# A change to a kernel

A Trainium2 kernel in raw Bass. Each change is traced through the code before it is run; then its result is given, and at the end why.

## The inputs

From the reference program:

~~~python
D_MODEL = 1024
BATCH = 1
SEQ = 256
DEPTH = 1
MEM_LEN = 256
RMS_EPS = 1e-6
NEG_INF = -1e30
FORCE = 1e6
POOL_WINDOWS = (2, 4, 8, 16)
POOL_GROUPS = len(POOL_WINDOWS)
POOL_GROUP_DIM = D_MODEL // 8
POOL_WIDTH = POOL_GROUPS * POOL_GROUP_DIM
NSA_HEADS = 16
NSA_KV_HEADS = 4
NSA_GROUP = NSA_HEADS // NSA_KV_HEADS
HEAD_DIM = 64
NSA_WIDTH = NSA_HEADS * HEAD_DIM
KV_WIDTH = NSA_KV_HEADS * HEAD_DIM
CMP_LEN = 32
CMP_STRIDE = 16
SEL_BLOCK = 64
N_SELECT = 16
WINDOW = 512
NSA_Q_BLOCK = 64
X_HEADS = 4
X_HEAD_DIM = 128
X_WIDTH = X_HEADS * X_HEAD_DIM
N_BUCKETS = 32
MAX_DISTANCE = 128
PEER_HEADS = 8
N_KEYS = 128
N_EXPERTS = N_KEYS * N_KEYS
PEER_QDIM = 256
PEER_HALF = PEER_QDIM // 2
PEER_TOPK = 16
PEER_TOKEN_BLOCK = 128
N_BRANCHES = 3
IN_WIDTHS = (POOL_WIDTH, NSA_WIDTH, 6 * KV_WIDTH, 3 * NSA_HEADS, X_WIDTH, N_BRANCHES * D_MODEL)
IN_SPLITS = tuple(int(s) for s in np.cumsum(IN_WIDTHS)[:-1])
D_IN = int(sum(IN_WIDTHS))
DEPTH_2 = 2
CHUNK = 64
Q_BLOCK = 128
def setup_inputs(seed=0):
    out = dict(first_inputs(seed))
    for name, value in second_inputs(seed + 1).items():
        if name != "x":
            out[name + "_2"] = value
    return out
def setup_inputs(seed=0):
    import zlib
    import numpy as np
    out = dict(_drawn_inputs(seed))
    spreads = {}
    factors = {'pe_k': 64.0,
     'g_mem': 8.0,
     'g_ffn': 5.171,
     'mix_norm_2': 2.75,
     'mla_q_norm_2': 8.0,
     'mla_kv_norm_2': 4.76,
     'ple_norm_2': 21.655}
    for name, (base, spread) in spreads.items():
        noise = np.random.default_rng([zlib.crc32(name.encode()), seed]).standard_normal(out[name].shape)
        drawn = base * np.exp(spread * noise) if base else spread * noise
        out[name] = __import__('jax').numpy.asarray(drawn.astype(out[name].dtype))
    for name, factor in factors.items():
        out[name] = (out[name] * factor).astype(out[name].dtype)
    return out
~~~

## The kernel

This version passes the check below. Parts that the changes do not touch are left out, as marked.

~~~python
import math
from contextlib import ExitStack
import concourse.bass as bass
from concourse import mybir
ALU = mybir.AluOpType
ACT = mybir.ActivationFunctionType
F32 = mybir.dt.float32
U32 = mybir.dt.uint32
F32R = mybir.dt.float32r
I32 = mybir.dt.int32
AX_X = mybir.AxisListType.X
P = 128
# ... lines 13 to 17 left out
NSA_HEADS, NSA_GROUPS, HEAD = 16, 4, 64
# ... lines 19 to 21 left out
CMP_SLOT = 32
# ... lines 23 to 46 left out
RING = 4
PANEL = FC * P
# ... lines 49 to 54 left out
        self.weight, self.rows, self.cols, self.width, self.act = weight, rows, cols, width, act
        self.first = 0
        self.split = None
        self.split_first = 0
class Step:
    def __init__(self, first, j, turn, per):
        self.j, self.turn, self.per, self.origin = j, turn, per, first
        self.slot = (first + j) % RING
        self.uses = (first + j) // RING + turn
        self.number = first + j + (turn * RING if per else 0)
    def at(self, f):
        if not self.per:
            return f(self.j)
        return f(self.j) + self.turn * (f(self.j + RING) - f(self.j))
def panels_of(eng, job, body, ahead=0):
    turns = (job.panels - ahead) // RING
    done = 0
    if turns >= 2 and job.first >= RING:
        with eng.Fori(0, turns) as i:
            for j in range(RING):
                body(Step(job.first, j, i, True))
        done = turns * RING
    for j in range(done, job.panels):
        body(Step(job.first, j, 0, False))
def over_partitions(row, n):
    return bass.AP(row.tensor, row.offset, [[0, n], [1, row.shape[-1]]])
def build(nc, a, out, onehot, inv_freq):
    ctx = ExitStack()
    with ctx:
# ... lines 84 to 86 left out
        def sem(name):
            if name not in sems:
                sems[name] = ctx.enter_context(nc.semaphore(name))
            return sems[name]
# ... lines 91 to 94 left out
        ring = sb("ring", [P, RING, PANEL])
# ... lines 96 to 185 left out
        which = part(2 * P).rearrange("p (s n) -> p s n", s=2)
# ... lines 187 to 196 left out
        w_high = parts_at("w_high", [2, PANEL], 0)
        h_high = parts_at("h_high", [FC, T], 2 * PANEL)
        h_low = parts_at("h_low", [FC, T], 2 * PANEL + FC * T)
        w_low = parts_at("w_low", [RING, PANEL], 0, ring_byte)
# ... lines 201 to 215 left out
        q2T = part(2048).rearrange("p (c t) -> p c t", c=8)
        qrT = part(2048).rearrange("p (c t) -> p c t", c=8)
        k2T = part(2048).rearrange("p (c t) -> p c t", c=8)
        v2 = part(2048).rearrange("p (t d) -> p t d", t=2)
# ... lines 220 to 245 left out
        def job(name, panels, kind, weight, cols, width, act, chunks=DC):
            return Job(name, panels, kind, lambda j: wv(weight), lambda j: chunks, cols, width, lambda j: act)
# ... lines 248 to 263 left out
        def ffn_jobs(i, s):
# ... lines 265 to 267 left out
            j1.split, j2.split = lambda j: (n_high, n_low), lambda j: (h_high, h_low)
            return [j1, j2]
        def ple_job(i):
            g, w = a["ple_w_gate_2"][i], a["ple_w_proj_2"][i]
            jb = Job(f"ple{i}", 8, "F", lambda j: wv(w if j % 2 else g), lambda j: 2 if j % 2 else DC,
                     lambda j: 256 * (j // 2), 256, None)
            jb.split = lambda j: (p_high[:, i], p_low[:, i]) if j % 2 else (n_high, n_low)
            return [jb]
        jobs += ffn_jobs(0, 0) + [
# ... lines 277 to 280 left out
            job("mla_o", 4, "F", a["mla_w_o_2"][0], lambda j: 256 * j, 256, nT),
        ] + ffn_jobs(0, 1) + ple_job(0) + ffn_jobs(1, 0) + [
            job("fq", 4, "F", a["fox_w_in_2"][0], lambda j: 256 * j, 256, nT),
            job("fk", 4, "F", a["fox_w_in_2"][0], lambda j: D + 256 * j, 256, nT),
            job("fv", 4, "T", a["fox_w_in_2"][0], lambda j: 2 * D + 256 * j, 256, nT),
            job("ff", 1, "T", a["fox_w_in_2"][0], lambda j: 3 * D, FOX_HEADS, nT),
            job("fox_o", 4, "F", a["fox_w_o_2"][0], lambda j: 256 * j, 256, nT),
        ] + ffn_jobs(1, 1) + ple_job(1)
        for j_ in jobs:
            if j_.name in ("mla_o", "fq", "fk", "fv", "ff", "fox_o"):
                j_.split = lambda j: (n_high, n_low)
        at = 0
        by_name = {}
        n_split = 0
        for j_ in jobs:
            j_.first, j_.split_first = at, n_split
            if j_.split:
                n_split += j_.panels
            at += j_.panels
            by_name[j_.name] = j_
        landed = [sem(f"landed{k}") for k in range(RING)]
        multiplied = sem("multiplied")
        emptied = [sem(f"emptied{k}") for k in range(RING)]
        high = sem("high")
        low = sem("low")
        def after(st, n):
# ... lines 307 to 320 stand in the diff
        def unit(lhs, rhs, scale, mask, width, v, outs, kind, extra=None):
            return dict(lhs=lhs, rhs=rhs, scale=scale, mask=mask, width=width, v=v, outs=outs, kind=kind, extra=extra)
        SEGS = {384: [(0, [(0, 0)]), (1, [(1, 0), (2, 1)])],
                512: [(0, [(0, 0), (1, 1)]), (1, [(2, 0), (3, 1)])]}
        def tok(ap, t):
            return ap[:, t * P:(t + 1) * P]
        nsa_units = []
        for b, (kT_, v_) in enumerate(((kselT, vsel), (kwinT, vwin))):
            for h in range(NSA_HEADS):
                g = h // HEADS_PER_GROUP
                lo = HEAD * (g % 2)
                nsa_units.append(unit(
                    [qT[lo:lo + HEAD, (g // 2) * 4 + h % 4, :]], [kT_[lo:lo + HEAD, g // 2, :]], 1.0, bias[:, h, :], 384,
# ... lines 334 to 339 left out
        mla_units = [unit([q2T[:, h, :], qrT[0:ROPE, h, :]], [k2T[:, h, :], krT[0:ROPE, :]], float(P + ROPE) ** -0.5,
                          chunked[:, :], 384, [v2[:, k, h * P:(h + 1) * P] for k in range(TT)],
                          [o2[:, t, h * P:(h + 1) * P] for t in range(TT)], "plain") for h in range(MLA_HEADS)]
        fox_units = [unit([q2T[:, h, :]], [k2T[:, h, :]], float(P) ** -0.5, ncum[:, h, :], 384,
                          [v2[:, k, h * P:(h + 1) * P] for k in range(TT)],
                          [o2[:, t, h * P:(h + 1) * P] for t in range(TT)], "fox", cumq[:, :, h]) for h in range(FOX_HEADS)]
        unit_base = {}
        n_ = 0
        for key, us in (("nsa", nsa_units), ("x", x_units), ("mla", mla_units), ("fox", fox_units)):
            unit_base[key] = (n_, us)
# ... lines 350 to 369 left out
        def norm(name, src, dst, gain, chunks, after_job=None):
            norms[name] = (len(norms), src, dst, GAIN_AT[gain[0]] + gain[1], chunks)
# ... lines 372 to 384 left out
        norm("ffn01", xT, nT, ("ffn_norm_2", 8), DC, "mla_o")
# ... lines 386 to 388 left out
        norm("ffn11", xT, nT, ("ffn_norm_2", 24), DC, "fox_o")
# ... lines 390 to 402 left out
        def _(sp):
            for jb in jobs:
                def load(st):
                    if not (isinstance(st.number, int) and st.number < RING):
                        sp.wait_ge(emptied[st.slot], st.uses)
                    c = jb.rows(st.j)
                    src = jb.weight(st.j)
                    cols = st.at(jb.cols)
                    src = src[:, :, bass.ds(cols, jb.width)] if st.per else src[:, :, cols:cols + jb.width]
                    dst = ring[:, st.slot, 0:c * jb.width].rearrange("p (c n) -> p c n", c=c)
                    sp.dma_start(dst, src).then_inc(landed[st.slot], 16)
                panels_of(sp, jb, load)
# ... lines 415 to 418 left out
        def _(pool):
# ... lines 420 to 437 left out
            for lo in (0, 2 * P):
                link(fill(causal[:, lo:lo + P], NEG, ALU.is_ge, 0, [[-1, P]], 1))
            for lo in (HEAD, 2 * P + HEAD):
                link(pool.memset(chunked[0:64, lo:lo + 64], NEG))
# ... lines 442 to 450 left out
            def early_squares(name):
                n = norms[name][0]
                e, after_job, width = early[name]
                total, one = squares[:, 0:width * T], squares[:, 512:512 + width * T]
                pool.wait_ge(normed, n)
                for g in range(DC // width - 1):
                    if after_job == "first":
                        pool.wait_ge(sem("first_chunk"), g + 1)
                    elif after_job.startswith("ple"):
                        pool.wait_ge(sem("sgate_free"), 2 + ple_pairs[after_job] + g + 1)
                    else:
                        no = by_name[after_job].first + g
                        pool.wait_ge(emptied[no % RING], no // RING + 1)
                    x_ = xT[:, g * width:(g + 1) * width, :].rearrange("p c t -> p (c t)")
# ... lines 465 to 471 left out
            for t in range(TT):
                for ph, rows in enumerate(("peer_u", "peer_v")):
                    src = a[rows][0]
# ... lines 475 to 499 left out
        def _(act):
# ... lines 501 to 519 left out
            def copy_out(dst, src):
                return act.activation(dst, src, ACT.Copy)
            def from_P(dst, cols=slice(0, 512), rows=slice(0, P), name="turned"):
                chP.take(act)
                copy_out(dst, psP[rows, cols]).then_inc(chP.free, 1)
            def quads(ap):
                return ap.rearrange("p (c t) -> p c t", c=4)
            def norm_root(name):
                n, src, dst, g, c = norms[name]
                if name in late:
                    act.wait_ge(src_ready, late.index(name) + 1)
                    act.activation(squares[:, 0:c * T].rearrange("p (c t) -> p c t", c=c)[:, :, P:T], src[:, 0:c, P:T],
                                   ACT.Square).then_inc(squared_s, 1)
                chP.take(act)
                if n > 0:
                    act.wait_ge(normed, n)
# ... lines 536 to 562 stand in the diff
                            act.wait_ge(chO.full, gu - LAG + 1)
                        chP.take(act)
                        copy_out(probT[:, gu % LAG, 0:w], psP[:, 0:w]).then_inc(chP.free, 1)
                        act.wait_ge(chP.free, chP.got)
                        act.sem_inc(probs_up, 1)
                    if s < n:
                        u, gu, w = us[s], base + s, us[s]["width"]
                        act.wait_ge(biased, gu + 1)
                        half = w - 2 * P
                        for t, (lo, hi) in enumerate(((0, half), (half, w))):
                            ins = act.activation(prob[:, gu % LAG, lo:hi], soft[:, gu % LAG, lo:hi], ACT.Exp,
# ... lines 574 to 576 left out
            def input_T(dst):
                for t in range(TT):
                    for h in range(2):
                        chP.take(act)
                        copy_out(dst[:, 4 * h:4 * h + 4, t * P:(t + 1) * P], quads(psP[:, :])).then_inc(chP.free, 1)
# ... lines 582 to 592 left out
            copy_out(table[0:NSA_HEADS, 0:T], psP[0:NSA_HEADS, 0:T]).then_inc(chP.free, 1)
# ... lines 594 to 597 left out
            def kv_out(st, bk):
                j = st.j
                if j < 2:
                    dst = (tokk, tokv)[j]
                    for par in range(2):
                        src = bk[64 * par:64 * par + 64, :].rearrange("p (c t) -> p c t", c=2)
                        copy_out(dst[0:64, par::2, :], src)
                        ins = copy_out(dst[64:128, par::2, 0:T - 1], src[:, :, 1:T])
                    return ins
                dst = (kselT, vsel, kwinT, vwin)[j - 2]
                return copy_out(dst, bk[:, :].rearrange("p (c t) -> p c t", c=2))
            empties("kv", kv_out)
# ... lines 610 to 616 left out
            def q_out(st, bk):
                g = st.j
                for par in range(2):
                    ins = act.activation(
                        qT[64 * (g % 2):64 * (g % 2) + 64, (g // 2) * 4 + par:(g // 2) * 4 + 4:2, :],
                        bk[64 * par:64 * par + 64, :].rearrange("p (c t) -> p c t", c=2), ACT.Copy, scale=HEAD ** -0.5)
                return ins
            empties("q", q_out)
            empties("gate_nsa", lambda st, bk: act.activation(
                gate_nsa, bk[:, :].rearrange("p (t n) -> p t n", t=TT)[:, :, 0:48], ACT.Sigmoid))
            def pairs(dst):
                return lambda st, bk: copy_out(dst[:, 2 * st.j:2 * st.j + 2, :], bk[:, :].rearrange("p (c t) -> p c t", c=2))
            def tokens(dst):
                return lambda st, bk: copy_out(dst[:, :, 256 * st.j:256 * st.j + 256], bk[:, :].rearrange("p (t n) -> p t n", t=2))
            empties("qx", pairs(qxT))
            empties("pool", pairs(uT))
            empties("kx", pairs(kxT))
            empties("vx", tokens(vx))
            chP.take(act)
            for par in range(2):
                ins = copy_out(kcT[64 * par:64 * par + 64, :, :],
                               psP[0:64, 0:4 * N_CMP].rearrange("p (g c) -> p g c", g=4)[:, par::2, :])
            ins.then_inc(chP.free, 1)
            chP.take(act)
            copy_out(vc, psP[:, 0:HEAD]).then_inc(chP.free, 1)
# ... lines 642 to 645 left out
            for t in range(TT):
                chP.take(act)
                copy_out(pcmpT[:, t], quads(psP[:, :])).then_inc(chP.free, 1)
# ... lines 649 to 652 left out
            def turn_back(dst, quarters, high_too=False):
                for t in range(TT):
                    for h in range(quarters):
                        chP.take(act)
                        if high_too:
                            copy_out(n_high[:, 4 * h:4 * h + 4, t * P:(t + 1) * P], quads(psP[:, :]))
                            turned_back.append(chP.got)
                        copy_out(dst[:, 4 * h:4 * h + 4, t * P:(t + 1) * P], quads(psP[:, :])).then_inc(chP.free, 1)
# ... lines 661 to 664 left out
            empties("merge", lambda st, bk: act.activation(
# ... lines 666 to 668 left out
            for j in range(PEER_HEADS):
                st = Step(by_name["peer_q"].first, j, 0, False)
                act.wait_ge(multiplied, st.number + 1)
                copy_out(qpT[:, 2 * j:2 * j + 2, :], bank[st.slot][:, :].rearrange("p (c t) -> p c t", c=2))\
                    .then_inc(emptied[st.slot], 1)
                if j == 1:
                    for q in range(4):
                        chP.take(act)
                        copy_out(subT[:, 4 * q:4 * q + 4, :], quads(psP[:, :])).then_inc(chP.free, 1)
                    act.wait_ge(chP.free, chP.got)
                    act.sem_inc(sem("sub_T"), 1)
                if j == 2:
                    for t in range(TT):
                        for h in range(2):
                            chP.take(act)
                            copy_out(hrow[:, t, 512 * h:512 * h + 512], psP[:, :]).then_inc(chP.free, 1)
                    act.wait_ge(chP.free, chP.got)
                    act.sem_inc(sem("hrow_T"), 1)
            for t in range(TT):
# ... lines 688 to 691 left out
                if t == 0:
                    act.wait_ge(sem("weights"), 1)
                    with act.Fori(0, SLOTS // GATHERS) as i:
                        for n, k in enumerate(BY_PE):
                            act.wait_ge(sem("pe_rows"), i * len(BY_PE) + (n + 1))
                            act.sem_inc(sem("act_turn"), 1)
                            copy_out(wcol[:, n:n + 1], wgt[:, 0, bass.ds(i * GATHERS + k, 1)]).then_inc(sem("wcol_ready"), 1)
                            act.wait_ge(sem("wcol_ready"), i * len(BY_PE) + (n + 1))
                            act.activation(diag[:, n, :], ident[:, :], ACT.Copy, scale=wcol[:, n:n + 1])\
                                .then_inc(sem("diagonal"), 1)
            norm_root("first")
            act.wait_ge(normed, norms["first"][0] + 1)
            for i in L:
                act.dma_start(p_in[:, i], a["p_2"][i, 0].rearrange("(t p) d -> p t d", p=P)).then_inc(sem("p_in"), 16)
            act.dma_start(posi[0:ROPE, :].bitcast(I32), over_partitions(a["positions_2"], ROPE)).then_inc(sem("pos_in"), 16)
# ... lines 707 to 721 stand in the diff
                    copy_out(n_high[:, 2 * q:2 * q + 2, :], nT[:, 2 * q:2 * q + 2, :]).then_inc(sem("n_high"), 1)
            def ffn_gates(i, s_):
                jb, jo = by_name[f"ffn_in{i}{s_}"], by_name[f"ffn_out{i}{s_}"]
                k0 = ffn_pairs[0]
                ffn_pairs[0] += FC // 2
                h0 = (2 * i + s_) * (FC // 2)
                def ahead(st):
                    high_ahead(jb, st)
                def one(st):
                    pair = k0 + (st.j // 2) + (st.turn * 2 if st.per else 0)
                    if st.j % 2 == 0:
                        act.wait_ge(sem("sgate_free"), pair + 1)
                        if st.per:
                            act.sem_inc(sem("act_turn"), 1)
                        act.wait_ge(multiplied, st.number + 1)
                        act.activation(sgate[:, (st.j // 2 + k0) % 2, :], bank[st.slot][:, :], ACT.Silu)\
                            .then_inc(emptied[st.slot], 1)
                        ahead(st)
                    else:
                        ahead(st)
                        act.wait_ge(sem("hidden_pair"), h0 + st.j // 2 + 1 + (st.turn * 2 if st.per else 0))
                        if st.per:
                            act.sem_inc(sem("act_turn"), 1)
                        at_ = st.at(lambda j: 2 * (j // 2))
                        dst = h_high[:, bass.ds(at_, 2), :] if st.per else h_high[:, at_:at_ + 2, :]
                        copy_out(dst, sgate[:, (st.j // 2 + k0) % 2, :].rearrange("p (c t) -> p c t", c=2))\
                            .then_inc(sem("h_high"), 1)
                panels_of(act, jb, one, ahead=2)
                high_of_each(jo.name)
            first_high("ffn_in00")
# ... lines 752 to 760 left out
            def swap(src):
                copy_out(rope_sw[0:32, :], src[32:64, :])
                return copy_out(rope_sw[32:64, :], src[0:32, :])
            act.wait_ge(sem("rope_go"), 1)
            swap(krT).then_inc(sem("swapped"), 1)
            def uq_out(st, bk):
                h = st.j
                act.wait_ge(sem("rope_go"), h + 2)
                copy_out(q2T[:, h, :], bk[:, 0:T])
                copy_out(rope_in[0:ROPE, :], bk[0:ROPE, T:2 * T])
                return swap(bk[:, T:2 * T])
            for h in range(MLA_HEADS):
                st = Step(by_name["uq"].first, h, 0, False)
                act.wait_ge(multiplied, st.number + 1)
                uq_out(st, bank[st.slot]).then_inc(emptied[st.slot], 1)
            for h in range(MLA_HEADS):
                st = Step(by_name["ukv"].first, h, 0, False)
                act.wait_ge(multiplied, st.number + 1)
# ... lines 779 to 785 stand in the diff
            act.wait_ge(chP.free, chP.got)
            for i in L:
                copy_out(p_high[:, i], pT[:, i]).then_inc(sem("p_high"), 1)
            attention("mla")
            turn_back(nT, 2, True)
            high_of_each("mla_o")
            norm_root("ffn01")
            norm_high("ffn01")
            ffn_gates(0, 1)
            def ple_gates(name):
                jb = by_name[name]
# ... lines 797 to 811 stand in the diff
            norm_high("ple0")
            ple_gates("ple0")
            norm_root("ffn10")
            norm_high("ffn10")
# ... lines 816 to 825 stand in the diff
            act.activation(ftmp[:, 2], ftmp[:, 2], ACT.Ln).then_inc(sem("fexp"), 1)
            attention("fox")
            turn_back(nT, 2, True)
            high_of_each("fox_o")
            norm_root("ffn11")
            norm_high("ffn11")
            ffn_gates(1, 1)
            norm_root("ple1")
# ... lines 834 to 836 left out
            for t in range(TT):
                for h in range(2):
                    chP.take(act)
                    copy_out(xrow[:, t, 512 * h:512 * h + 512], psP[:, :]).then_inc(sem("out_rows"), 1)
# ... lines 841 to 843 left out
        def _(pe):
            def products(name, ready=None, only=None, pairs_ready=None):
                jb = by_name[name]
                if ready is not None:
                    pe.wait_ge(*ready)
                def one(st):
                    if jb.split:
                        pe.wait_ge(low, split_no(jb, st) + 1)
                    else:
                        pe.wait_ge(landed[st.slot], st.uses * 16 + 16)
                    if not (isinstance(st.uses, int) and st.uses == 0):
# ... lines 855 to 862 stand in the diff
                        passes = ((ring[:, st.slot, 0:c * w].rearrange("p (c n) -> p c n", c=c), jb.act(st.j)),)
                    kind = jb.kind(st.j) if callable(jb.kind) else jb.kind
                    bk = bank[st.slot]
                    groups = []
                    if kind == "F":
                        for m in range(0, w, P):
                            mw = min(P, w - m)
                            o = (m // P) * T
                            groups.append((bk[0:mw, o:o + T], lambda wt, act_, k, m=m, mw=mw: (wt[:, k, m:m + mw], act_[:, k, :])))
                    else:
                        lo = 0
                        if kind == "FT":
                            groups.append((bk[:, 0:T], lambda wt, act_, k: (wt[:, k, 0:P], act_[:, k, :])))
                            lo = P
                        for t in range(TT):
                            o = T + t * P if kind == "FT" else t * T
                            groups.append((bk[:, o:o + w - lo],
                                           lambda wt, act_, k, t=t, lo=lo: (act_[:, k, t * P:(t + 1) * P], wt[:, k, lo:w])))
                    for n_, (dst, ops) in enumerate(groups):
                        for k in range(c):
                            if pairs_ready and st.j == 0 and n_ == 0 and k % 2 == 0:
                                pe.wait_ge(pairs_ready[0], pairs_ready[1] + k // 2 + 1)
                            for i_, (wt, act_) in enumerate(passes):
                                lhs, rhs = ops(wt, act_, k)
                                mm = pe.matmul(dst, lhs, rhs, start=(k == 0 and i_ == 0), stop=(k == c - 1 and i_ == len(passes) - 1))
                    mm.then_inc(multiplied, 1)
                if only is None:
                    panels_of(pe, jb, one)
                else:
                    for j in only:
                        one(Step(jb.first, j, 0, False))
            def all_left(name):
                last = by_name[name].first + by_name[name].panels
                for k in range(RING):
                    pe.wait_ge(emptied[k], (last - 1 - k) // RING + 1)
            def turn(pieces):
# ... lines 899 to 903 left out
            def norm_sum(name):
                n, src, dst, g, c = norms[name]
# ... lines 906 to 911 left out
                else:
                    e, after_job, width = early[name]
                    pe.wait_ge(early_sum, e + 1)
                    chP.claim(pe)
                    for k in range(width):
                        pe.matmul(psP[:, 0:T], ones[:, :], squares[:, k * T:(k + 1) * T], start=(k == 0), stop=False)
                    pe.wait_ge(squared_v, n + 1)
                    for k in range(width):
                        mm = pe.matmul(psP[:, 0:T], ones[:, :], squares[:, 1024 + k * T:1024 + (k + 1) * T], start=False,
                                       stop=(k == width - 1))
                mm.then_inc(chP.full, 1)
            def attention(key):
                base, us = unit_base[key]
                n = len(us)
                for s in range(n + LAG):
                    if s < n:
                        u = us[s]
                        ps = psS[chS.claim(pe)]
                        half = u["width"] - T
                        for t, (lo, hi) in enumerate(((0, half), (half, u["width"]))):
                            for k, (ql, kr) in enumerate(zip(u["lhs"], u["rhs"])):
                                mm = pe.matmul(ps[:, lo:hi], ql[:, t * P:(t + 1) * P], kr[:, 0:hi - lo],
                                               start=(k == 0), stop=(k == len(u["lhs"]) - 1))
                        mm.then_inc(chS.full, 1)
                    if 2 <= s < n + 2:
                        gu, w = base + s - 2, us[s - 2]["width"]
                        pe.wait_ge(exped, gu + 1)
                        turn([(o, prob[:, gu % LAG, o:o + P]) for o in range(0, w, P)])
                    if s >= LAG:
                        gu, u = base + s - LAG, us[s - LAG]
                        pe.wait_ge(probs_up, gu + 1)
                        lo = chO.claim(pe) * T
                        dv = u["v"][0].shape[1]
                        for t, pieces in SEGS[u["width"]]:
                            for k, (c, kt) in enumerate(pieces):
                                mm = pe.matmul(psO[:, lo + t * dv:lo + (t + 1) * dv], probT[:, gu % LAG, c * P:(c + 1) * P],
                                               u["v"][kt], start=(k == 0), stop=(k == len(pieces) - 1))
                        mm.then_inc(chO.full, 1)
            def rows_to_T(src, blocks):
                for t in range(TT):
                    for q in range(blocks // 4):
                        turn([(j * P, src[:, t, (4 * q + j) * P:(4 * q + j + 1) * P]) for j in range(4)])
# ... lines 954 to 958 left out
            turn([(0, rows_in[0:N_GAINS, :])])
            pe.wait_ge(sem("pe_in"), 32)
            turn([(0, pe_in[0:32, :])])
# ... lines 962 to 988 left out
            for par in range(2):
                ps = psS[chS.claim(pe)]
                lo = HEAD * par
# ... lines 992 to 1002 left out
            for g in range(NSA_GROUPS):
                ps = psS[chS.claim(pe)]
                lo = CMP_SLOT * g
# ... lines 1006 to 1067 left out
            for pair in range(PEER_HEADS // 2):
# ... lines 1069 to 1074 left out
                if pair < 2:
                    key_scores(1, pair + 2)
# ... lines 1077 to 1101 left out
            for i in L:
                turn([(c * T + t * P, p_in[:, i, t, c * P:(c + 1) * P]) for c in range(2) for t in range(TT)])
            attention("mla")
            pe.wait_ge(sem("attended"), 2)
            rows_to_T(o2, 8)
            products("mla_o", (sem("o_low"), 4))
# ... lines 1108 to 1113 left out
            products("fq", pairs_ready=(sem("n_low"), PAIRS * split_norms.index("mix1")))
            products("fk")
            products("fv")
            products("ff")
# ... lines 1118 to 1133 left out
            all_left("ff")
            attention("fox")
            pe.wait_ge(sem("attended"), 3)
            rows_to_T(o2, 8)
            products("fox_o", (sem("o_low"), 8))
# ... lines 1139 to 1143 left out
            for t in range(TT):
                for q in range(2):
                    turn([(j * P, xT[:, 4 * q + j, t * P:(t + 1) * P]) for j in range(4)])
        @block.vector
        def _(dve):
# ... lines 1149 to 1153 left out
            def tt(o, x, y, op):
                return dve.tensor_tensor(o, x, y, op)
            def ts(o, x, s1, op0, s2=None, op1=None):
                return dve.tensor_scalar(o, x, s1, s2, op0, op1) if op1 is not None else dve.tensor_scalar(o, x, s1, None, op0)
# ... lines 1158 to 1161 left out
            def do_norm(name):
                n, src, dst, g, c = norms[name]
                sq = squares[:, 0:c * T].rearrange("p (c t) -> p c t", c=c)
                if name in late:
                    dve.sem_inc(src_ready, 1)
                    tt(sq[:, :, 0:P], src[:, 0:c, 0:P], src[:, 0:c, 0:P], ALU.mult).then_inc(squared_v, 1)
                else:
                    width = early[name][2]
                    x_ = src[:, c - width:c, :]
                    tt(squares[:, 1024:1024 + width * T].rearrange("p (c t) -> p c t", c=width), x_, x_, ALU.mult)\
# ... lines 1172 to 1176 left out
                def low_half(q):
# ... lines 1178 to 1180 left out
                    tt(n_low[:, h_, :], nT[:, h_, :], n_high[:, h_, :].bitcast(F32), ALU.subtract).then_inc(sem("n_low"), 1)
                for k in range(c):
                    ins = stt(dst[:, k, :], src[:, k, :], gains[:, g + k:g + k + 1], rstd[:, :], ALU.mult, ALU.mult)
# ... lines 1184 to 1186 left out
                        ins.then_inc(norm_pair, 1)
                    if name in split_norms and k % 2 and k > 1:
                        low_half(k // 2 - 1)
                ins.then_inc(normed, 1)
                dve.wait_ge(normed, n + 1)
                if c == DC:
                    dve.sem_inc(norm_pair, PAIRS if name == "first" else 1)
                if name in split_norms:
# ... lines 1195 to 1203 stand in the diff
                    low_part(*target)
            def first_low(name):
                for j in range(2):
                    low_part(by_name[name], Step(by_name[name].first, j, 0, False))
            def low_after(name):
                low_ahead(by_name[name], Step(by_name[name].first, by_name[name].panels - 1, 0, False))
            def o_low(n):
                for t in range(TT):
                    for h in range(2):
# ... lines 1213 to 1215 left out
                        tt(n_low[x_], nT[x_], n_high[x_].bitcast(F32), ALU.subtract).then_inc(sem("o_low"), 1)
            def empties(name, body):
                jb = by_name[name]
                def one(st):
                    if jb.split and st.j < jb.panels - 1:
                        low_ahead(jb, st)
                    dve.wait_ge(multiplied, st.number + 1)
                    body(st, bank[st.slot]).then_inc(emptied[st.slot], 1)
                panels_of(dve, jb, one)
            def settle(name):
                last = by_name[name].first + by_name[name].panels
                for k in range(RING):
                    dve.wait_ge(emptied[k], (last - 1 - k) // RING + 1)
            def halves(ap):
                return ap.rearrange("p (c t) -> p c t", c=2)
            def attention(key):
# ... lines 1232 to 1237 stand in the diff
                        dve.wait_ge(exped, gu + 1)
                        link(dve.reciprocal(inv[:, sl, :], sums[:, sl, :]))
                        scal = inv
                        if u["kind"] == "gated":
                            link(tt(coef[:, sl, :], inv[:, sl, :], u["extra"], ALU.mult))
                            scal = coef
                    if s < n:
                        v, gv, w = us[s], base + s, us[s]["width"]
# ... lines 1246 to 1251 left out
                        if v["kind"] == "fox":
                            for t, (lo, hi) in enumerate(segs):
                                ins = stt(soft[:, sl, lo:hi], soft[:, sl, lo:hi], v["extra"][:, t:t + 1], causal[:, lo:hi],
                                          ALU.add, ALU.add)
                            link(ins)
                        for t, (lo, hi) in enumerate(segs):
                            ins = dve.tensor_reduce(nmax[:, sl, t:t + 1], soft[:, sl, lo:hi], AX_X, ALU.max, negate=True)
                        ins.then_inc(biased, 1)
                    if s >= LAG:
                        sl = gu % LAG
                        lo = chO.take(dve) * T
                        dv = u["v"][0].shape[1]
                        for t in range(TT):
                            src = psO[:, lo + t * dv:lo + (t + 1) * dv]
# ... lines 1266 to 1272 left out
            dve.sem_inc(sem("sgate_free"), 2)
# ... lines 1274 to 1276 left out
            dve.wait_ge(multiplied, 1)
            for k, (tok_, blk) in enumerate(((tokk, blkk), (tokv, blkv))):
# ... lines 1279 to 1281 left out
                for g in range(NSA_GROUPS):
# ... lines 1283 to 1286 left out
                    ins = tt(blk[:, :, g, 0:N_CMP], win, peb, ALU.add)
# ... lines 1288 to 1290 left out
            last = by_name["pool"]
# ... lines 1292 to 1294 left out
            for g, win in enumerate((2, 4, 8, 16)):
# ... lines 1296 to 1298 left out
                while step < win:
                    dst = bufs[n % 2]
                    tt(dst[:, step:T], src[:, step:T], src[:, 0:T - step], ALU.add)
                    link(dve.tensor_copy(dst[:, 0:step], src[:, 0:step]))
                    src, step, n = dst, 2 * step, n + 1
                link(tt(mixT[:, 2, 0:win], src[:, 0:win], icount[:, 0:win], ALU.mult))
                tt(uT[:, g, 0:win], mixT[:, 2, 0:win], uT[:, g, 0:win], ALU.subtract)
                link(stt(uT[:, g, win:T], src[:, win:T], 1.0 / win, uT[:, g, win:T], ALU.mult, ALU.subtract))
# ... lines 1307 to 1311 left out
            for par in range(2):
                def mine(ap, c):
                    return ap.rearrange("p (n e r) c -> p n e r c", e=2, r=4)[:, :, par, :, 0:c]
                ps = psS[chS.take(dve)]
                tt(mine(scmp, N_CMP), mine(ps[:, :].rearrange("p (n c) -> p n c", c=16), N_CMP), mine(bcmp, N_CMP),
# ... lines 1317 to 1321 left out
            tt(scmp, scmp, over_c(cstat[:, 0]), ALU.subtract).then_inc(sem("cmp_scores"), 1)
# ... lines 1323 to 1327 left out
            g_last = by_name["gate_nsa"].first
            dve.wait_ge(emptied[g_last % RING], g_last // RING + 1)
            link(tt(c3, c2, gate_nsa[:, :, 0:NSA_HEADS], ALU.mult))
            link(ts(c3[:, 0], c3[:, 0], has[:, 0:1], ALU.mult))
            link(tt(scmp, scmp, over_c(cstat[:, 3]), ALU.mult))
# ... lines 1333 to 1351 left out
            def by_gate(branch):
                def body(st, bk):
                    return tt(merge[:, 8 * branch + 2 * st.j:8 * branch + 2 * st.j + 2, :], halves(bk[:, :]),
                              merge[:, 8 * branch + 2 * st.j:8 * branch + 2 * st.j + 2, :], ALU.mult)
                return body
            m_last = by_name["merge"].first + 11
            for k in range(RING):
                dve.wait_ge(emptied[k], (m_last - k) // RING + 1)
            empties("pool_out", by_gate(0))
# ... lines 1361 to 1365 left out
            tt(merge[:, 0:8, :], merge[:, 0:8, :], merge[:, 8:16, :], ALU.add).then_inc(sem("merged"), 1)
            def add_pair(scale):
                def body(st, bk):
# ... lines 1369 to 1422 left out
            def gates_of(t):
# ... lines 1424 to 1426 left out
                tt(g3, best, top_b, ALU.subtract).then_inc(sem("best_ready"), 1)
# ... lines 1428 to 1434 left out
            def dot_rows(t, lo, rounds):
                before = 2 * t * ROUNDS + lo
                with dve.Fori(0, rounds) as i:
# ... lines 1438 to 1442 left out
                    dve.tensor_copy(dots[:, t, bass.ds(i * GATHERS + lo * GATHERS, GATHERS)], dcol).then_inc(sem("dots_part"), 1)
                    dve.wait_ge(sem("dots_part"), i + (lo + 1))
# ... lines 1445 to 1466 left out
            for t in range(TT):
# ... lines 1468 to 1482 left out
                if t == 0:
# ... lines 1484 to 1488 left out
                    for q in range(2):
                        y_ = yacc[:, t, 512 * q:512 * q + 512]
                        link(tt(y_, bank[q][:, :], y_, ALU.add))
# ... lines 1492 to 1494 left out
            for t in range(TT):
                for q in range(2):
                    ps = psS[chS.take(dve)]
                    x_ = xT[:, 4 * q:4 * q + 4, t * P:(t + 1) * P]
                    tt(x_, ps[:, :].rearrange("p (c t) -> p c t", c=4), x_, ALU.add).then_inc(chS.free, 1)
# ... lines 1500 to 1502 left out
            def ffn(i, s):
                jb, jo = by_name[f"ffn_in{i}{s}"], by_name[f"ffn_out{i}{s}"]
                k0 = pairs_done[0]
                pairs_done[0] += FC // 2
                h0 = (2 * i + s) * (FC // 2)
                def ahead(st):
                    low_ahead(jb, st)
                def one(st):
                    if st.j % 2 == 0:
                        ahead(st)
                        return
                    gate_slot = (st.slot - 1) % RING
                    g_uses = (jb.first + st.j - 1) // RING + 1
                    more = st.turn * 2 if st.per else 0
                    dve.wait_ge(emptied[gate_slot], st.turn + g_uses)
                    dve.wait_ge(multiplied, st.number + 1)
                    sg = halves(sgate[:, (st.j // 2 + k0) % 2, :])
                    tt(sg, halves(bank[st.slot][:, :]), sg, ALU.mult).then_inc(emptied[st.slot], 1)
                    dve.wait_ge(emptied[st.slot], st.uses + 1)
                    dve.sem_inc(sem("hidden_pair"), 1)
                    ahead(st)
                    at_ = st.at(lambda j: 2 * (j // 2))
                    both = slice(at_, at_ + 2) if not st.per else bass.ds(at_, 2)
                    dve.wait_ge(sem("h_high"), h0 + st.j // 2 + 1 + more)
                    tt(h_low[:, both, :], sg, h_high[:, both, :].bitcast(F32), ALU.subtract).then_inc(sem("h_low"), 1)
                    dve.wait_ge(sem("h_low"), h0 + st.j // 2 + 1 + more)
                    dve.sem_inc(sem("sgate_free"), 1)
                panels_of(dve, jb, one, ahead=2)
                for j in range(DC):
                    st = Step(jo.first, j, 0, False)
                    if j < DC - 1:
                        low_ahead(jo, st)
                    dve.wait_ge(multiplied, st.number + 1)
                    stt(xT[:, j, :], bank[st.slot][:, 0:T], 0.5, xT[:, j, :], ALU.mult, ALU.add).then_inc(emptied[st.slot], 1)
                settle(f"ffn_out{i}{s}")
            def ple(i):
                name = f"ple{i}"
                k0 = pairs_done[0]
                pairs_done[0] += 4
                def one(st):
                    if st.j < by_name[name].panels - 1:
                        low_ahead(by_name[name], st)
                    if st.j % 2 == 0:
                        return
                    gate_slot = (st.slot - 1) % RING
                    g_uses = (by_name[name].first + st.j - 1) // RING + 1
                    dve.wait_ge(emptied[gate_slot], st.turn + g_uses if st.per else g_uses)
                    if st.per:
                        dve.sem_inc(sem("dve_turn"), 1)
                    dve.wait_ge(multiplied, st.number + 1)
                    at_ = st.at(lambda j: 2 * (j // 2))
                    x_ = xT[:, bass.ds(at_, 2), :] if st.per else xT[:, at_:at_ + 2, :]
                    sg = halves(sgate[:, (st.j // 2 + k0) % 2, :])
                    tt(sg, halves(bank[st.slot][:, :]), sg, ALU.mult).then_inc(emptied[st.slot], 1)
                    dve.wait_ge(emptied[st.slot], st.uses + 1)
                    if st.per:
                        dve.sem_inc(sem("dve_turn"), 1)
                    tt(x_, x_, sg, ALU.add).then_inc(sem("sgate_free"), 1)
                for j in range(by_name[name].panels):
                    one(Step(by_name[name].first, j, 0, False))
                dve.wait_ge(sem("sgate_free"), pairs_done[0] + 2)
            first_low("ffn_in00")
# ... lines 1565 to 1579 left out
            link(tt(cosT[R, :], cosT[R, :], cosT[R, :], ALU.mult))
            ts(cosT[R, :], cosT[R, :], -2.0, ALU.mult, 1.0, ALU.add)
            link(ts(sinT[0:32, :], sinT[0:32, :], -1.0, ALU.mult))
            for name, dst in (("cq", cqT), ("ckv", None)):
                st = Step(by_name[name].first, 0, 0, False)
                dve.wait_ge(multiplied, st.number + 1)
                bk = bank[st.slot]
                if dst is not None:
                    link2 = dve.tensor_copy(dst, halves(bk[:, :]))
# ... lines 1589 to 1591 left out
                link2.then_inc(emptied[st.slot], 1)
                dve.wait_ge(emptied[st.slot], st.uses + 1)
            do_norm("cq")
            do_norm("ckv")
            def rotate(dst, src):
                link(tt(rope_sw[R, :], rope_sw[R, :], sinT[R, :], ALU.mult))
                link(tt(src, src, cosT[R, :], ALU.mult))
                link(tt(dst, src, rope_sw[R, :], ALU.add))
                dve.sem_inc(sem("rope_go"), 1)
            dve.sem_inc(sem("rope_go"), 1)
            dve.wait_ge(sem("swapped"), 1)
            rotate(krT[R, :], krT[R, :])
            for h in range(MLA_HEADS):
# ... lines 1605 to 1611 stand in the diff
            attention("mla")
            dve.sem_inc(sem("attended"), 1)
            o_low(0)
            empties("mla_o", add_pair(1.0))
            settle("mla_o")
            do_norm("ffn01")
            low_after("mla_o")
            ffn(0, 1)
            do_norm("ple0")
            low_after("ffn_out01")
            ple(0)
# ... lines 1623 to 1627 left out
            for name in ("fq", "fk", "fv", "ff"):
                panels_of(dve, by_name[name], lambda st: low_ahead(by_name[name], st), ahead=2)
            st = Step(by_name["ff"].first, 0, 0, False)
            dve.wait_ge(multiplied, st.number + 1)
            f3 = [ftmp[:, k].rearrange("p (t h) -> p t h", t=TT) for k in range(6)]
            fb = bass.AP(fbias.tensor, fbias.offset, [list(fbias.ap[0]), [0, TT], [1, FOX_HEADS]])
            tt(f3[0], bank[st.slot][:, :].rearrange("p (t n) -> p t n", t=TT)[:, :, 0:FOX_HEADS], fb, ALU.add)\
                .then_inc(emptied[st.slot], 1)
            dve.wait_ge(emptied[st.slot], st.uses + 1)
# ... lines 1637 to 1643 left out
            link(tt(logf, f3[3], f3[2], ALU.subtract))
# ... lines 1645 to 1657 left out
            attention("fox")
            dve.sem_inc(sem("attended"), 1)
            o_low(4)
            empties("fox_o", add_pair(1.0))
            settle("fox_o")
            do_norm("ffn11")
            low_after("fox_o")
# ... lines 1665 to 1667 left out
            ple(1)
# ... lines 1669 to 1697 left out
~~~

## The check

Each version is built for the chip and then run in the instruction-level simulator with its race detector on. The run must end, and the outputs must be finite and agree with the reference within bounds. A version can fail by a data race, a semaphore race, a deadlock, NaN or inf, wrong values, a read of memory that it has not written, or a refusal by the build. The simulator fills memory that was never written with NaN and refuses most reads of bytes that still belong to an earlier tile.

## Change 1, to the kernel above

~~~diff
--- before.py
+++ after.py
@@ -307,14 +307,22 @@
             return Step(st.origin, st.j + n, st.turn, st.per)
         def split_no(job_, st):
             return st.number - job_.first + job_.split_first
-        def halved(job_, st):
-            return (job_.split_first + st.j) % 2, job_.rows(st.j) * job_.width
+        def high_of(job_, st):
+            n = job_.rows(st.j) * job_.width
+            if job_.name.startswith("ple"):
+                lo = 2048 * (st.j % 2)
+                return w_high[:, (st.j // 2) % 2, lo:lo + n], n, (1, 2, 2)[st.j] if st.j < 3 else 3
+            return w_high[:, (job_.split_first + st.j) % 2, 0:n], n, 1
         in_parts = [(j_, k) for j_ in jobs if j_.split for k in range(j_.panels)]
+        def first_part(key, s, make):
+            if key in ("mla", "fox") and s in (4, 6):
+                jb = by_name[key + "_o"]
+                make(jb, Step(jb.first, (s - 4) // 2, 0, False))
         def two_on(job_, st):
             if st.per or st.j + 2 < job_.panels:
                 return job_, after(st, 2)
             n = job_.split_first + st.j + 2
-            if n >= len(in_parts) or (in_parts[n][0].name == "mla_o" and job_.name != "mla_o"):
+            if n >= len(in_parts) or (in_parts[n][0].name in ("mla_o", "fox_o") and job_ is not in_parts[n][0]):
                 return None
             jb, k = in_parts[n]
             return jb, Step(jb.first, k, 0, False)
@@ -536,27 +544,37 @@
                 act.activation(root[:, :], psP[:, 0:T], ACT.Sqrt, scale=1.0 / (P * c), bias=eps[:, 0:1]).then_inc(rooted, 1)
                 act.wait_ge(rooted, n + 1)
                 act.sem_inc(chP.free, 1)
-            def empties(name, body, also=None):
+            def empties(name, body):
                 jb = by_name[name]
                 def one(st):
+                    if jb.split:
+                        high_ahead(jb, st)
                     act.wait_ge(multiplied, st.number + 1)
                     if st.per:
                         act.sem_inc(sem("act_turn"), 1)
                     body(st, bank[st.slot]).then_inc(emptied[st.slot], 1)
-                    if also:
-                        also(jb, st)
                 panels_of(act, jb, one)
             def high_part(jb, st):
-                par, n = halved(jb, st)
+                dst, n, apart = high_of(jb, st)
                 act.wait_ge(landed[st.slot], st.uses * 16 + 16)
-                act.wait_ge(multiplied, st.number - 1)
+                act.wait_ge(multiplied, st.number - apart)
                 if st.per:
                     act.sem_inc(sem("act_turn"), 1)
-                copy_out(w_high[:, par, 0:n], ring[:, st.slot, 0:n]).then_inc(high, 1)
+                copy_out(dst, ring[:, st.slot, 0:n]).then_inc(high, 1)
+            def high_ahead(jb, st):
+                target = two_on(jb, st)
+                if target:
+                    high_part(*target)
+            def high_of_each(name):
+                panels_of(act, by_name[name], lambda st: high_ahead(by_name[name], st), ahead=2)
+            def first_high(name):
+                for j in range(2):
+                    high_part(by_name[name], Step(by_name[name].first, j, 0, False))
             def attention(key):
                 base, us = unit_base[key]
                 n = len(us)
                 for s in range(n + 2):
+                    first_part(key, s, high_part)
                     if s >= 2:
                         gu, w = base + s - 2, us[s - 2]["width"]
                         if gu >= LAG:
@@ -707,15 +725,6 @@
             act.dma_start(freq[0:ROPE, :], inv_freq).then_inc(sem("pos_in"), 16)
             act.dma_start(fbias, over_partitions(a["fox_b_f_2"], P)).then_inc(sem("pos_in"), 16)
             ffn_pairs = [0]
-            def high_ahead(jb, st):
-                target = two_on(jb, st)
-                if target:
-                    high_part(*target)
-            def high_of_each(name):
-                panels_of(act, by_name[name], lambda st: high_ahead(by_name[name], st), ahead=2)
-            def first_high(name):
-                for j in range(2):
-                    high_part(by_name[name], Step(by_name[name].first, j, 0, False))
             def norm_high(name):
                 for q in range(PAIRS):
                     act.wait_ge(norm_pair, PAIRS * whole[name] + q + 1)
@@ -779,7 +788,6 @@
                 copy_out(k2T[:, h, :], bank[st.slot][:, 0:T])
                 copy_out(v2[:, :, h * P:(h + 1) * P], bank[st.slot][:, T:2 * T].rearrange("p (t n) -> p t n", t=2))\
                     .then_inc(emptied[st.slot], 1)
-            first_high("mla_o")
             for i in L:
                 chP.take(act)
                 copy_out(pT[:, i].rearrange("p c t -> p (c t)"), psP[:, :]).then_inc(chP.free, 1)
@@ -797,15 +805,12 @@
                 k0 = ffn_pairs[0]
                 ffn_pairs[0] += 4
                 def one(st):
+                    high_ahead(jb, st)
                     if st.j % 2 == 0:
-                        pair = k0 + (st.j // 2) + (st.turn * 2 if st.per else 0)
-                        act.wait_ge(sem("sgate_free"), pair + 1)
-                        if st.per:
-                            act.sem_inc(sem("act_turn"), 1)
+                        act.wait_ge(sem("sgate_free"), k0 + st.j // 2 + 1)
                         act.wait_ge(multiplied, st.number + 1)
                         act.activation(sgate[:, (st.j // 2 + k0) % 2, :], bank[st.slot][:, :], ACT.Sigmoid)\
                             .then_inc(emptied[st.slot], 1)
-                    high_ahead(jb, st)
                 for j in range(jb.panels):
                     one(Step(jb.first, j, 0, False))
             norm_root("ple0")
@@ -816,10 +821,9 @@
             ffn_gates(1, 0)
             norm_root("mix1")
             norm_high("mix1")
-            empties("fq", pairs(q2T), high_ahead)
-            empties("fk", pairs(k2T), high_ahead)
-            empties("fv", tokens(v2), high_ahead)
-            high_ahead(by_name["ff"], Step(by_name["ff"].first, 0, 0, False))
+            empties("fq", pairs(q2T))
+            empties("fk", pairs(k2T))
+            empties("fv", tokens(v2))
             act.wait_ge(sem("forget"), 1)
             act.activation(ftmp[:, 1], ftmp[:, 1], ACT.Exp, scale=-1.0).then_inc(sem("fexp"), 1)
             act.wait_ge(sem("forget"), 2)
@@ -855,8 +859,8 @@
                         pe.wait_ge(emptied[st.slot], st.uses)
                     c, w = jb.rows(st.j), jb.width
                     if jb.split:
-                        par, n = halved(jb, st)
-                        wh, wl = (x.rearrange("p (c n) -> p c n", c=c) for x in (w_high[:, par, 0:n], w_low[:, st.slot, 0:n]))
+                        wh, n, _ = high_of(jb, st)
+                        wh, wl = (x.rearrange("p (c n) -> p c n", c=c) for x in (wh, w_low[:, st.slot, 0:n]))
                         ah, al = jb.split(st.j)
                         passes = ((wh, al), (wl, ah), (wh, ah))
                     else:
@@ -1195,9 +1199,9 @@
                     low_half(PAIRS - 1)
             lows = [0]
             def low_part(jb, st):
-                par, n = halved(jb, st)
+                wh, n, _ = high_of(jb, st)
                 dve.wait_ge(high, split_no(jb, st) + 1)
-                tt(w_low[:, st.slot, 0:n], ring[:, st.slot, 0:n], w_high[:, par, 0:n].bitcast(F32), ALU.subtract).then_inc(low, 1)
+                tt(w_low[:, st.slot, 0:n], ring[:, st.slot, 0:n], wh.bitcast(F32), ALU.subtract).then_inc(low, 1)
             def low_ahead(jb, st):
                 target = two_on(jb, st)
                 if target:
@@ -1232,6 +1236,7 @@
                 base, us = unit_base[key]
                 n = len(us)
                 for s in range(n + LAG):
+                    first_part(key, s, low_part)
                     if s >= LAG:
                         gu, u = base + s - LAG, us[s - LAG]
                         sl = gu % LAG
@@ -1605,7 +1610,6 @@
                 st = Step(by_name["uq"].first, h, 0, False)
                 dve.wait_ge(emptied[st.slot], st.uses + 1)
                 rotate(qrT[R, h, :], rope_in[R, :])
-            first_low("mla_o")
             for i in L:
                 dve.wait_ge(sem("p_high"), i + 1)
                 tt(p_low[:, i], pT[:, i], p_high[:, i].bitcast(F32), ALU.subtract).then_inc(sem("p_low"), 1)
~~~

### Trace

1. Hunks in order.
   - `high_of` replaces `halved`. Ple jobs pick w_high half `(st.j // 2) % 2` with offset 2048 for odd j, and `apart` is 1, 2, 2, then 3. Other jobs keep parity and `apart` 1. `first_part` is new, and `two_on` now also stops before fox_o.
   - ACT `empties` loses `also` and calls `high_ahead` first for split jobs. `high_part` waits `multiplied >= number - apart`. The helpers move up. ACT `attention` calls `first_part`.
   - The old helper definitions go, and `first_high("mla_o")` goes.
   - `ple_gates`: `high_ahead` moves first, and the per-turn code goes.
   - fq, fk and fv drop `high_ahead`, as does the extra ff call.
   - PE reads `wh` from `high_of`.
   - DVE `low_part` does the same. DVE `attention` calls `first_part`, and `first_low("mla_o")` goes.

2. The meaning of `multiplied`. Each panel ends with `mm.then_inc(multiplied, 1)`, so a value of v means panels 0 to v-1 are complete. With `apart` 1, the copy for panel N starts once panels up to N-2 are done, so panel N-1 may still be in the PE. That is safe only when N and N-1 use different w_high halves, or different columns of one half. For ordinary jobs the half is `(split_first + j) % 2`, which alternates along the split sequence. In rolled loops four panels pass per turn, so parity holds.

3. Inside a ple job starting at panel N:
   - j=0 writes half 0, columns 0:2048.
   - j=1 writes half 0, 2048:2560, waiting `multiplied >= N-1`.
   - j=2 writes half 1, 0:2048, waiting N.
   - j=3 writes half 1 at 2048, waiting N.
   - j=4 rewrites the place of j=0, waiting N+1, so panel N is done.
   - j=5 waits N+2, j=6 waits N+3 and j=7 waits N+4, each one past the panel that used the same place.
   Reuse inside ple closes on `apart` 3. The bound 2560 <= PANEL rests on FC, whose value is left out.

4. Entry into ple. Does panel N-1, the last ffn_out panel, use half 1? Ple j=0 always takes half 0, so ple's `split_first` must be even. Let F be the number of ffn_in panels. `for j in range(DC)` with `jo.first` gives ffn_out 8 panels. Each ffn then counts F+8 split panels.
   - The split jobs before ple0 are ffn00 (F+8), mla_o (4) and ffn01 (F+8). The sum is 2F+20, which is even for any F.
   - The left-out mla jobs are not in the list that sets `split`, and only ffn and ple set it themselves.
   So for ple0, ffn_out01 j=7 has index 2F+19 and uses half 1, while j=6 uses half 0. Ple0 j=0 waits N-1, which covers j=6. Ple0 j=1 waits the same. Ple0 j=2 writes half 1 and waits N, which covers ffn_out j=7. Entry into ple0 closes.

5. Exit from ple0. ffn_in10 j=0 has index 2F+28, half 0, and waits N+7. Its half was last used by ple j=4 and j=5, which are done. ffn_in10 j=1 goes to half 1 and waits N+8, covering ple j=6 and j=7. This closes.

6. Entry into ple1. The count continues from 2F+28:
   - ffn10 ends at 3F+36.
   - fq, fk and fv add 12, giving 3F+48.
   - `job("ff", 1, ...)` adds one panel, and "ff" is in the split list, giving 3F+49.
   - fox_o adds 4, giving 3F+53.
   - ffn11 adds F+8, giving 4F+61, which is odd for every F.
   So ffn_out11 j=7 has index 4F+60 and uses half 0, columns 0:PANEL. That is the half ple1 j=0 writes. The single ff panel flips the parity, and the ple branch ignores it.

7. Does anything else order the two? The copy is issued from `high_of_each("ffn_out11")` at st.j=6, following the pattern of `high_of_each(jo.name)`. `two_on` gives n = split_first+8, which is ple1 panel 0, and the new exclusion names only mla_o and fox_o. `high_part` then executes two waits.
   - `act.wait_ge(landed[st.slot], ...)`: the load of panel N waits only for `emptied` of N-4, four panels back.
   - `act.wait_ge(multiplied, st.number - apart)`: the value is N-1, met when ffn_out j=6 finishes.
   ACT then writes w_high[0, 0:2048]. The PE goes straight on to panel N-1, whose passes `((wh, al), (wl, ah), (wh, ah))` read that half for every k. ACT's earlier queue entries are high parts of earlier panels and wait for nothing about N-1's completion.
   The Trainium skill's architecture page says engines run in parallel and are ordered only through semaphores, so nothing holds this write behind the PE's reads.

8. Is the overlap rescued by the PE being ahead? It cannot be on a guaranteed basis. The wait value N-1 is reached before PE work on N-1 completes, and `multiplied` reaches N only afterwards. Ple1 j=1 also waits only N-1 and writes columns 2048:2560 of the same half, inside the ffn_out panel if PANEL reaches that far. Ple1 j=2 writes half 1, last used by ffn_out j=6, and is safe. So the hazard is the write of j=0, and of j=1 as well. Numbers may also be damaged, but the unordered pair comes first.

9. fox_o and mla_o first parts. fv j=3 and ff j=0 both target fox_o, and `job_ is not in_parts[n][0]` returns None. Attention supplies panels 0 and 1 at s=4 and s=6 on both ACT and DVE. fox_o j=0 then supplies panel 2, so each part is made once and in order, and the `high` and `low` counts agree. fv j=2 still supplies ff.

10. Could the attention placement deadlock? DVE at s=4 waits for the high part that ACT issues after its s=3 body. ACT's s=3 needs `biased` for unit 3 and the PE transpose of unit 1. DVE and PE supply these in their own s <= 3 work. The s=6 case has the same shape. The left-out LAG and channel depths prevent a full proof, but the printed lines show no cycle.

11. `high_ahead` before the body in `empties`: for panel j it waits `multiplied >= number+1`, which the body also waits for. The landing of j+2 needs panel j-2 emptied, which came earlier. In `ple_gates`, panel j+2 needs panel j-2 emptied, done by ACT for even j from 2 on and by DVE for j=0 and odd j. Neither waits for the current sigmoid, so this closes.

12. Weighing. Ple0 is sound, reuse within ple is sound, and the attention move shows no fault. At ple1, the odd split count puts the last ffn_out11 panel in half 0, and ACT overwrites that half after waiting only for the panel before it. This holds for any F. The forecast is a data race on w_high between ACT's write and the PE's read.

Verdict before the run: it fails with a data race (chance of passing: 4 in 100).

### Result

The version failed with a data race.

~~~text
RaceCondition: Single-core race (core 0)
WRITE(w_high_49) without proper synchronization with prior op READ(w_high_49) which is PE instruction #9322, but this WRITE is only synchronized with PE instructions through #9319.
Prior Instruction I-9615 :  PE Matmult out=[dt.float32@bank1_set:[[512, 128], [1, 256]]] in=[dt.float32r@h_high_50_set:[[5632, 128], [1, 256]], dt.float32r@w_high_49_set:[[5632, 128], [1, 128]]] start_tensor_calc=False stop_tensor_calc=False tile_size=(128, 128) tile_position=(0, 0) 
Current Instruction I-3622 : ACT Activation wait:S[multiplied]>=221 out=[dt.float32r@w_high_49_set:[[5632, 128], [1, 2048]]] in=[dt.float32@ring_set+5632:[[11264, 128], [1, 2048]], 0, 1, 0] func=ActivationFunctionType.Copy  update:S[high]++1
~~~

## Trying a fix

Steps 6 and 7 found it: ACT I-3622 writes 2048 columns of w_high after `multiplied>=221`, while PE I-9615, a product with `h_high` and so an ffn_out panel, reads that half; the wait covers PE only through #9319. The ple half must follow `split_first`.

~~~diff
--- before.py
+++ after.py
@@ -312,5 +312,5 @@
             if job_.name.startswith("ple"):
                 lo = 2048 * (st.j % 2)
-                return w_high[:, (st.j // 2) % 2, lo:lo + n], n, (1, 2, 2)[st.j] if st.j < 3 else 3
+                return w_high[:, (job_.split_first + st.j // 2) % 2, lo:lo + n], n, (1, 2, 2)[st.j] if st.j < 3 else 3
             return w_high[:, (job_.split_first + st.j) % 2, 0:n], n, 1
         in_parts = [(j_, k) for j_ in jobs if j_.split for k in range(j_.panels)]
~~~

Ple1 now starts in half 1, last read by ffn_out11 j=6, which its wait covers; j=2 takes half 0 after j=7 has finished. Ple0 keeps its halves, since its `split_first` is even. ACT, PE and DVE share `high_of`, and four panels per rolled turn keep the parity. No count or space changes. The remaining risk is a fault in ple1 or the left-out end that this race hid, which seems small because ple0 got through. Chance of passing: 93 in 100.

The patched version passed the check.

The run confirms that the race is gone and that no second fault shows in the check; it was not run on a chip. The patch cures the fault: ple1 starts in the half that ffn_out11 j=6 read, and no wait is added. Nothing of the change is given up, the longer `apart` distances included. `high_of` serves ACT, PE and DVE, so the printed lines show no other place to mend.

## Why change 1 failed

A part copied with `apart` 1 must avoid the columns of `w_high` that the panel just before it reads. The half that ffn_out11 j=7 reads follows the running split index, so ple1 has to start from `split_first` too, or wait for that panel as well.

Before the change, `halved` gave ple parts `(job_.split_first + st.j) % 2` like the rest, so neighbours always differed.

On a chip the failing version could be harmed as well, since only semaphores order ACT's write and the PE's reads.

The trace in hindsight. The forecast was right. Step 6 decided it with the odd split count, and step 7 tied that to the wait for N-1. The doubt about PANEL in steps 3 and 8 is settled by the message's shapes: 5632/2 = 2816, above 2560, so in the failing version ple1 j=1 also writes columns that panel N-1 reads. Step 10 rested on left-out LAG and channel depths; the patched version keeps that placement and does not deadlock.

To carry over. When one kind of job gets its own rule for choosing a half of a two-half buffer, check at each entry and exit that every write either avoids the columns that unfinished panels read or waits for those panels. An odd panel count in between, here the single `ff` panel, can make one instance safe and the next a race.
